# Decoder layer with convolution, gated recurrence, routed experts and gated projection

A Trainium2 kernel in raw Bass, and a series of changes to it. Each change is traced through the code, then its result is given.

The kernel runs one layer over 256 prompt and 8 sample tokens: a dense front whose halves pass through a long convolution and a gated recurrence, a mixing projection added back to `h`, a router over 32 experts, a gated projection and a final normalisation. Weight chunks stream through a 12-slot `ring`, dense results rotate over PSUM banks 0 to 2, and banks 3 to 7 carry transposes, sums and router logits. Tokens are sorted by expert into `xsort`; the main loop takes one 64-column window per expert, stores the results to `y_dram`, and an overflow loop handles experts with more than 64 tokens. The engines run separate instruction streams, and every hand-over between them is a semaphore count. The gpsimd engine then gathers each token's two result rows through `rowix`, and the vector engine adds them to `h` with their weights.

## The inputs

The reference program's inputs, by name, type and shape:

~~~text
x_prompt: float32 [1, 256, 2048]
x_sample: float32 [8, 1, 2048]
state_conf_conv: float32 [1, 8, 30, 1024]
state_lru_conv: float32 [1, 8, 3, 1024]
state_lru_h: float32 [1, 8, 1024]
p_prompt: float32 [1, 1, 256, 256]
p_sample: float32 [1, 8, 1, 256]
norm1_g: float32 [1, 2048]
w_in: float32 [1, 2048, 4096]
b_in: float32 [1, 4096]
conf_dw_w: float32 [1, 31, 1024]
conf_dw_b: float32 [1, 1024]
conf_ln_g: float32 [1, 1024]
conf_ln_b: float32 [1, 1024]
lru_conv_w: float32 [1, 4, 1024]
lru_conv_b: float32 [1, 1024]
lru_wa: float32 [1, 8, 128, 128]
lru_ba: float32 [1, 8, 128]
lru_wx: float32 [1, 8, 128, 128]
lru_bx: float32 [1, 8, 128]
lru_lambda: float32 [1, 1024]
w_out: float32 [1, 2048, 2048]
norm2_g: float32 [1, 2048]
w_grp: float32 [1, 2048, 4]
b_grp: float32 [1, 4]
w_rt: float32 [1, 2048, 32]
b_rt: float32 [1, 32]
w_gate: float32 [1, 32, 2048, 512]
w_up: float32 [1, 32, 2048, 512]
w_down: float32 [1, 32, 512, 2048]
ple_norm_g: float32 [1, 2048]
w_ple: float32 [1, 256, 2048]
w_pg: float32 [1, 2048, 2048]
b_pg: float32 [1, 2048]
final_g: float32 [2048]
~~~

## The kernel

This version passes the check below. Parts that the changes do not touch are left out, as marked.

~~~python
import numpy as np
import concourse.bass as bass
from concourse import mybir
from concourse.alu_op_type import AluOpType as ALU
ACT = mybir.ActivationFunctionType
F32 = mybir.dt.float32
I32 = mybir.dt.int32
U32 = mybir.dt.uint32
AX = mybir.AxisListType.X
D = 2048
SEQ = 256
NB = 8
TOK = SEQ + NB
DC = 1024
CK = 31
LK = 4
E = 32
NG = 4
EG = E // NG
F = D // 4
DP = 256
EPS = 1e-6
P = 128
KD = D // P
TC = DC // P
ROWS = [P, P, NB]
NS = 12
CH_IN = 32
CH_OUT = 16
CH_PLE = 2
CH_FRONT = CH_IN + CH_OUT + CH_PLE
CH_EXP = 12
CH_PG0 = CH_FRONT + E * CH_EXP
WIN = 64
NSLOT = 2 * TOK
XW = NSLOT + WIN
HALF = NSLOT // 2
YROWS = -(-2 * XW // (2 * P)) * 2 * P
MAX_OVER = NSLOT // WIN
V_CW = 0
V_N1, V_PN, V_BIN, V_BPG, V_DWB, V_LNG, V_LNB = 248, 264, 280, 312, 328, 336, 344
V_LW, V_LB, V_BA, V_BX, V_LAM, V_H0 = 352, 384, 392, 400, 408, 416
NV = 480
GROUP_COL = [0, 256, 512, 768, 2048, 2560, 3072, 3584]
UW = CK - 1 + TOK
LW = LK - 1 + TOK
CT_IN, CT_OUT, CT_PLE, CT_PG = 0, 32, 48, 64
def build(nc, a, o):
    top = [((nc.sbuf_base + 31) // 32) * 32]
    def region(size):
        at = top[0]
        top[0] += size
        assert top[0] <= nc.sbuf_usable_end, (top[0], nc.sbuf_usable_end)
        return at
    def place(name, shape, dt, at):
        return nc.alloc_sbuf_tensor_at(name, shape, dt, offset=at)
    def sem(name):
        return nc.alloc_semaphore(name)
    r_ring = region(NS * 8192)
    r_h = region(3 * 8192)
    r_big = region(KD * XW * 4)
    r_xs = region(3 * 8192)
    r_xt = region(KD * TOK * 4)
    r_const = region(10616)
    ring = place("ring", [P, NS, D], F32, r_ring)
    h = place("h", [P, 3, D], F32, r_h)
    U = place("U", [P, TC, UW], F32, r_big)
    at = r_big + TC * UW * 4
    mix = place("mix", [P, KD, TOK], F32, at)
    stage = place("stage", [P, 2, DC], F32, at)
    lstage = place("lstage", [P, DC], F32, at + 8192)
    vrow = place("vrow", [P, 5, P], F32, at + 12288)
    ptmp = place("ptmp", [P, 240], F32, at + 14848)
    at += KD * TOK * 4
    L = place("L", [P, TC, LW], F32, at)
    at += TC * LW * 4
    wr = place("wr", [P, KD, NG + E], F32, at)
    at += KD * (NG + E) * 4
    br = place("br", [P, NG + E], F32, at)
    at += 160
    htail = place("htail", [P, TC, NB + 1], F32, at)
    at += 288
    assert at <= r_big + KD * XW * 4
    sdump2 = place("sdump2", [P, 512], F32, r_big + 4 * 8192)
    xsort = place("xsort", [P, KD, XW], F32, r_big)
    g0 = place("g0", [P, 3, D], F32, r_big)
    hg = place("hg", [P, 3, D], F32, r_big)
    fing = place("fing", [P, D], F32, r_big + 3 * 8192)
    xdump = place("xdump", [P, 2, D], F32, r_xs)
    sdump = place("sdump", [P, 512], F32, r_xs + 12288)
# ... lines 91 to 95 left out
    R = place("R", [P, 4, TOK], F32, r_xs + 16640)
    I = place("I", [P, 2, TOK], F32, r_xs + 20864)
# ... lines 98 to 104 left out
    iota = place("iota", [P, NSLOT], F32, r_xt + 6336)
    rxT = place("rxT", [P, 3, TOK], F32, r_xt + 13632)
    prow = place("prow", [P, 3, DP], F32, r_xt + 8448)
    pT = place("pT", [P, 2, TOK], F32, r_xt + 11520)
    xwin = place("xwin", [P, KD, WIN], F32, r_xt)
    ysb = place("ysb", [P, 2, D // 2], F32, r_xt + 4096)
    hid = place("hid", [P, 4, WIN], F32, r_xt + 12288)
    sgl = place("sgl", [P, F], F32, r_xt + 13312)
    at = r_const
    ident = place("ident", [P, P], F32, at)
    ones = place("ones", [P, P], F32, at + 512)
    vT = place("vT", [P, NV], F32, at + 1024)
    T = place("T", [P, 4, TOK], F32, at + 2944)
# ... lines 118 to 133 left out
    def rt(name, shape, dt=F32):
        n = 4
        for s in shape[1:]:
            n *= s
        x = place(name, shape, dt, ra + rsz[0])
        rsz[0] += (n + 31) // 32 * 32
        assert rsz[0] <= 7392
        return x
# ... lines 142 to 159 left out
    asg = rt("asg", [P, 3, E])
    rank = rt("rank", [P, 3, E])
    cnt = rt("cnt", [P, E])
    off = rt("off", [P, E])
    pos = rt("pos", [P, 2, 3])
    rnk = rt("rnk", [P, 2, 3])
    tri = rt("tri", [P, P])
    i32r = rt("i32r", [P, E])
    prod = rt("prod", [P, 3, E])
    over = rt("over", [P, E, 4])
    oidx = rt("oidx", [P, E, 4])
    osel = rt("osel", [P, E, 4])
    opr = rt("opr", [P, E, 4])
    win64 = rt("win64", [P, 4])
    pidx = rt("pidx", [P, 1])
    otab = rt("otab", [P, 2])
    otabi = rt("otabi", [P, 2], I32)
    ps = nc.alloc_psum_tensor("ps", [P, 8, 512], F32)
    y_dram = nc.dram_tensor("y_sorted", (YROWS, D), F32, kind="Internal").ap()
    ov_dram = nc.dram_tensor("over_table", (MAX_OVER, 2), I32, kind="Internal").ap()
    slot_loaded = [sem(f"slot_loaded{i}") for i in range(NS)]
    chunk_used = sem("chunk_used")
    x_loaded = [sem(f"x_loaded{c}") for c in range(3)]
    late_rows = sem("late_rows")
    rows_loaded = sem("rows_loaded")
    gates_loaded = sem("gates_loaded")
    router_loaded = sem("router_loaded")
    p_loaded = sem("p_loaded")
    fing_loaded = sem("fing_loaded")
    consts_ready = sem("consts_ready")
    iotas_ready = sem("iotas_ready")
    act_order = sem("act_order")
    dve_order = sem("dve_order")
    zeros_ready = sem("zeros_ready")
    ms_ready = sem("ms_ready")
    root_ready = sem("root_ready")
    dg_ready = sem("dg_ready")
# ... lines 197 to 287 left out
    def freed(n):
        return n + 1 if n < CT_OUT else n + 1 - KD
    def used(n):
        if n < CH_IN + CH_OUT:
            if n % 4 == 3:
                return acc_full, n + 1
            return chunk_used, 3 * (n // 4) + n % 4 + 1
        if n < CH_FRONT:
            return acc_full, CT_PG
        m = n - CH_PG0
        if m % 4 == 3:
            return acc_full, CT_PG + m + 1
        return chunk_used, 3 * (CH_IN + CH_OUT) // 4 + 6 * E + 3 * (m // 4) + m % 4 + 1
    def used_expert(e, j):
        if j in (6, 7):
            return main["products"], e + 1
        if j == CH_EXP - 1:
            return main["down"], e + 1
        part = j // 2 if j < 8 else j - 5
        return chunk_used, e * 6 + (3 * (CH_IN + CH_OUT) // 4 + part + 1)
    def gate_tail(m):
        return sq[:, m % 2, :]
    def slot(n):
        return n % NS
    def slot_count(n):
        return 16 * sum(2 if m < CH_IN // 2 else 1 for m in range(slot(n), n + 1, NS))
    gate_v = a["w_gate"].rearrange("l e (p k) f -> p (l e) (k f)", k=KD)
    up_v = a["w_up"].rearrange("l e (p k) f -> p (l e) (k f)", k=KD)
    def down_view(e, t):
        return a["w_down"].rearrange("l e (t p) d -> t p (l e) d", p=P)[t, :, bass.ds(e, 1), :]
    def expert_view(e, j):
        if j < 8:
            return (gate_v, up_v)[j % 2][:, bass.ds(e, 1), j // 2 * D:(j // 2 + 1) * D]
        return down_view(e, j - 8)
    @block.sync
    def _(sp):
# ... lines 324 to 339 left out
        for n, (dst, src) in enumerate(row_loads(a, vrow, stage, lstage, g2)):
            if n == N_ROWS:
                for m in range(4):
                    load(m)
            sp.dma_start(dst, src).then_inc(rows_loaded if n < N_ROWS else late_rows, 16)
        for n in range(4, CH_FRONT):
            load(n)
# ... lines 347 to 357 left out
        with sp.If(n_over > 0):
            sp.wait_ge(main["down"], E)
            with sp.Fori(0, n_over) as i:
                e = sp.value_load(ov_dram[bass.ds(i, 1), 0:1], min_val=0, max_val=E - 1)
# ... lines 362 to 368 left out
        for c in (2, 0):
            sp.wait_ge(y_ready, 1 if c == 2 else 2)
            dst = o["y_prompt"][0, c * P:(c + 1) * P, :] if c < 2 else o["y_sample"][:, 0, :]
            sp.dma_start(dst, hg[0:ROWS[c], c, :]).then_inc(out_done, 16)
        sp.wait_ge(out_done, 48)
    @block.gpsimd
    def _(pool):
        pool.memset(ident[:, :], 0.0).then_inc(consts_ready, 1)
        pool.memset(ones[:, :], 1.0).then_inc(consts_ready, 1)
        pool.memset(U[:, :, 0:CK - 1], 0.0).then_inc(consts_ready, 1)
        pool.memset(L[:, :, 0:LK - 1], 0.0).then_inc(consts_ready, 1)
        pool.memset(zeros[:, :], 0.0).then_inc(zeros_ready, 1)
        pool.wait_ge(consts_ready, 4)
        pool.affine_select(out=ident[:, :], in_=ident[:, :], compare_op=ALU.not_equal, fill=1.0,
                           base=0, pattern=[[-1, P]], channel_multiplier=1).then_inc(consts_ready, 1)
        pool.dma_start(o["conf_sample"][0, :, 0:CK - 2, :], a["state_conf_conv"][0, :, 1:CK - 1, :])\
            .then_inc(state_out, 16)
        pool.dma_start(o["lru_sample"][0, :, 0:LK - 2, :], a["state_lru_conv"][0, :, 1:LK - 1, :])\
            .then_inc(state_out, 16)
        pool.wait_ge(acc_full, 8)
        pool.wait_ge(zeros_ready, 1)
        for x in range(2):
            pool.dma_start(y_dram[x * YROWS // 2:(x + 1) * YROWS // 2, :].rearrange("(p r) (a b) -> p (r a) b", p=P, b=512),
                           zeros[:, :].unsqueeze(1).broadcast_to([P, YROWS // P * 2, 512])).then_inc(y_out, 16)
        pool.wait_ge(tail_taken, 1)
        pool.dma_start(o["conf_prompt"][0, 0, :, :], sc_out[0:CK - 1, :]).then_inc(state_out, 16)
        pool.dma_start(o["conf_sample"][0, :, CK - 2, :], sc_out[CK - 1:CK - 1 + NB, :]).then_inc(state_out, 16)
        pool.wait_ge(tail_taken, 2)
        pool.dma_start(o["lru_prompt"][0, 0, :, :], sl_out[0:LK - 1, :]).then_inc(state_out, 16)
        pool.dma_start(o["lru_sample"][0, :, LK - 2, :], sl_out[LK - 1:LK - 1 + NB, :]).then_inc(state_out, 16)
        pool.wait_ge(tail_taken, 3)
        pool.dma_start(o["h_prompt"][0, :, :], sh_out[0:1, :]).then_inc(state_out, 16)
        pool.dma_start(o["h_sample"][0, :, :], sh_out[1:1 + NB, :]).then_inc(state_out, 16)
        pool.memset(tri[:, :], 1.0).then_inc(iotas_ready, 1)
        pool.wait_ge(iotas_ready, 1)
        pool.affine_select(out=tri[:, :], in_=tri[:, :], compare_op=ALU.is_gt, fill=0.0, base=0,
                           pattern=[[1, P]], channel_multiplier=-1).then_inc(iotas_ready, 1)
        pool.iota(i32r[:, :], [[1, E]], base=0, channel_multiplier=0,
                  allow_small_or_imprecise_dtypes=True).then_inc(iotas_ready, 1)
        pool.iota(win64[:, :], [[WIN, 4]], base=WIN, channel_multiplier=0,
                  allow_small_or_imprecise_dtypes=True).then_inc(iotas_ready, 1)
        pool.iota(pidx[:, :], [[0, 1]], base=0, channel_multiplier=1,
                  allow_small_or_imprecise_dtypes=True).then_inc(iotas_ready, 1)
        pool.wait_ge(acc_full, CT_OUT)
        pool.iota(iota[:, :], [[1, NSLOT]], base=0, channel_multiplier=0,
                  allow_small_or_imprecise_dtypes=True).then_inc(iotas_ready, 1)
        pool.dma_start(prow[:, 0:2, :], a["p_prompt"][0, 0].rearrange("(c p) d -> p c d", p=P)).then_inc(p_loaded, 16)
        pool.dma_start(prow[0:NB, 2, :], a["p_sample"][0, :, 0, :]).then_inc(p_loaded, 16)
        pool.wait_ge(table_ready, 1)
        pool.dma_start(ov_dram[:, :], otabi[0:MAX_OVER, :]).then_inc(table_out, 16)
        def rows_of(row):
            return y_dram[bass.ds(row, WIN), :].rearrange("r (h c) -> h r c", h=2)
        with pool.Fori(0, E, 2) as e2:
            for par in range(2):
                start = pool.value_load(offs[0:1, bass.ds(e2 + par, 1)], min_val=0, max_val=NSLOT)
                pool.wait_ge(main["evac"], 2 * (e2 + par) + 2)
                pool.wait_ge(y_out, 16 * (e2 + par + 2))
                pool.dma_start(rows_of(start), ysb[:, par, :]).then_inc(y_out, 16)
        pool.wait_ge(table_out, 16)
        n_over = pool.value_load(offs[0:1, 40:41], min_val=0, max_val=MAX_OVER)
        pool.wait_ge(y_out, 16 * (E + 2))
        with pool.If(n_over > 0):
            pool.sem_inc(over_free, 1)
            with pool.Fori(0, n_over) as i:
                start = pool.value_load(ov_dram[bass.ds(i, 1), 1:2], min_val=0, max_val=NSLOT)
                pool.wait_ge(extra["evac"], 2 * i + 2)
                pool.dma_start(rows_of(start + XW), ysb[:, 0, :]).then_inc(over_out, 16)
                pool.wait_ge(over_out, 16 * (i + 1))
                pool.sem_inc(over_free, 1)
        pool.wait_ge(main["window"], E + 1)
        for c in (2, 0, 1):
            r = ROWS[c]
            for q, g in ((0, g0), (1, g1)):
                pool.indirect_dma_start(g[0:r, c, :], None, y_dram[:, :],
                                        bass.IndirectOffsetOnAxis(ap=rowix[0:r, q, c:c + 1], axis=0))\
                    .then_inc(rows_back[c], 16)
        pool.wait_ge(state_out, 16 * 8)
    @block.tensor
    def _(pe):
        def turn(out, src, r):
            if r == P:
                return pe.transpose(out, src, ident[:, :])
            return pe.matmul(out, src, ident[:, :], start=True, stop=True)
# ... lines 452 to 482 left out
        def turn_states(first):
            if first == 0:
                pe.wait_ge(late_rows, 32)
            for j in range(first, first + 4):
                if j >= 4:
                    pe.wait_ge(state_used, j - 3)
                b = 3 + j % 4
                pe.transpose(ps[:, b, 0:120], stage[0:120, 0, j * P:(j + 1) * P], ident[0:120, 0:120])
                pe.transpose(ps[:, b, 120:240], stage[0:120, 1, j * P:(j + 1) * P], ident[0:120, 0:120])\
                    .then_inc(state_turned, 1)
        def turn_lru_states():
            pe.wait_ge(vec_ready, 1)
            for j in range(TC):
                last = pe.transpose(ps[:, 7, j * 24:(j + 1) * 24], lstage[0:24, j * P:(j + 1) * P], ident[0:24, 0:24])
            last.then_inc(state_turned, 1)
        def turn_x(base, src, ready):
            pe.wait_ge(dg_ready, ready)
            for k in range(KD):
                if k >= 4:
                    if k % 2 == 0:
                        pe.wait_ge(xT_dve, base + k // 2 - 1)
                    else:
                        pe.wait_ge(xT_act, base + k // 2 - 1)
                for c in range(3):
                    r = ROWS[c]
                    last = pe.matmul(ps[:, 3 + k % 4, c * P:c * P + r], src(c, k), dg[0:r, c, 0:r], start=True, stop=True)
                last.then_inc(x_turned, 1)
        turn_x(0, lambda c, k: h[0:ROWS[c], c, k * P:(k + 1) * P], 3)
        def lru_gates(j):
            if j == 0:
                pe.wait_ge(gates_loaded, 32)
            pe.wait_ge(lconv_done, j + 1)
            if j >= 1:
                pe.wait_ge(gates_taken, j)
            pe.matmul(ps[:, 3, 0:TOK], wa[:, j, :], lxc[:, j, :], start=True, stop=True)
            pe.matmul(ps[:, 4, 0:TOK], wx[:, j, :], lxc[:, j, :], start=True, stop=True).then_inc(gates_full, 1)
        def mean():
            pe.wait_ge(conv_done, TC)
            for j in range(TC):
                mm = pe.matmul(ps[:, 6, 0:TOK], ones[:, :], mix[:, j, :], start=(j == 0), stop=(j == TC - 1))
            mm.then_inc(mean_full, 1)
        def var(p):
            pe.wait_ge(sq_ready, 2 * p + 2)
            for j in range(2 * p, 2 * p + 2):
                mm = pe.matmul(ps[:, 7, 0:TOK], ones[:, :], sq[:, j % 2, :], start=(j == 0), stop=(j == TC - 1))
            mm.then_inc(sq_used, 1)
        def wait_xT(k):
            if k % 2 == 0:
                pe.wait_ge(xT_dve, k // 2 + 1)
            else:
                pe.wait_ge(xT_act, k // 2 + 1)
        for n in range(CT_OUT):
            dense(n, 4 * (n // 4), xT, KD, wait_xT if n == 0 else None)
            if n < 2:
                turn_states(4 * n)
# ... lines 538 to 545 left out
        def wait_mix(k):
            if k < TC:
                pe.wait_ge(mixc_ready, k + 1)
            else:
                pe.wait_ge(mixr_ready, k - TC + 1)
        def turn_back(m, base_free):
            pe.wait_ge(hT_ready, m + 1)
            if m >= 2:
                pe.wait_ge(h_added, m - 1)
            for c in range(3):
                r = ROWS[c]
                last = turn(ps[0:r, 3 + m % 2, c * P:(c + 1) * P], hT_tile(m)[:, c * P:c * P + r], r)
            last.then_inc(h_turned, 1)
        def hT_tile(m):
            return hT[:, m % 2, :]
        def turn_tails(which):
            if which:
                pe.wait_ge(tail_taken, which)
            pe.wait_ge(rx_ready, 2 * which + 1)
            for j in range(TC):
                src, r = [(U[:, j, SEQ:UW], CK - 1 + NB), (L[:, j, SEQ:LW], LK - 1 + NB), (htail[:, j, :], 1 + NB)][which]
                last = turn(ps[0:r, 5 + j // 4, (j % 4) * P:(j % 4 + 1) * P], src, r)
            last.then_inc(tail_turned, 1)
        def turn_router(m):
            pe.wait_ge(h_added, m + 1)
            if m:
                pe.wait_ge(rx_ready, m)
            if m in (1, 3, 5):
                pe.wait_ge(tail_taken, m // 2 + 1)
            for c in range(3):
                r = ROWS[c]
                last = pe.transpose(ps[:, 6, c * P:c * P + r], h[0:r, c, m * P:(m + 1) * P], ident[0:r, 0:r])
            last.then_inc(r_turned, 1)
        def logits(m):
            if m == 0:
                pe.wait_ge(router_loaded, 16 * 4)
            pe.wait_ge(rx_ready, m + 1)
            for c in range(3):
                r = ROWS[c]
                mm = pe.matmul(ps[0:r, 7, c * 64:c * 64 + NG + E], rxT[:, m % 3, c * P:c * P + r], wr[:, m, :],
                               start=(m == 0 and c == 0), stop=(m == KD - 1), skip_group_check=True)
            if m == KD - 1:
                mm.then_inc(logits_full, 1)
        for n in range(CT_OUT, CT_PLE):
            m = n - CT_OUT
            dense(n, CH_IN + 4 * (m // 4), mix, KD, wait_mix if m == 0 else None)
            if m >= 1:
                turn_back(m - 1, 0)
            if m >= 3:
                logits(m - 3)
            if m >= 2:
                turn_router(m - 2)
            if m in (2, 4, 6):
                turn_tails(m // 2 - 1)
            if m in (8, 9):
                k = m - 8
                if k == 0:
                    pe.wait_ge(p_loaded, 32)
                    pe.wait_ge(tail_taken, 3)
                else:
                    pe.wait_ge(pT_ready, 1)
                for c in range(3):
                    r = ROWS[c]
                    last = pe.transpose(ps[:, 5, c * P:c * P + r], prow[0:r, c, k * P:(k + 1) * P], ident[0:r, 0:r])
                last.then_inc(p_turned, 1)
        turn_back(KD - 1, 0)
        logits(KD - 3)
        turn_router(KD - 2)
        logits(KD - 2)
        turn_router(KD - 1)
        logits(KD - 1)
        pe.wait_ge(pT_ready, 2)
        for n in range(CT_PLE, CT_PLE + 12):
            dense(n, CH_IN + CH_OUT, pT, 2)
        pe.wait_ge(assigned, 1)
        pe.wait_ge(iotas_ready, 5)
        for c in range(3):
            r = ROWS[c]
            for cc in range(c + 1):
                rr = ROWS[cc]
                pe.matmul(ps[0:r, 6, c * 64:c * 64 + E], ones[0:rr, 0:r] if cc < c else tri[0:r, 0:r],
                          asg[0:rr, cc, :], start=(cc == 0), stop=(cc == c))
        for c in range(3):
            mm = pe.matmul(ps[:, 6, 192:192 + E], ones[0:ROWS[c], :], asg[0:ROWS[c], c, :],
                           start=(c == 0), stop=(c == 2))
        mm.then_inc(ranks_full, 1)
        for n in range(CT_PLE + 12, CT_PG):
            dense(n, CH_IN + CH_OUT, pT, 2)
        pe.wait_ge(onehot_ready, 3)
        m = 0
        for half in range(2):
            for k in range(KD):
                if m >= 2:
                    pe.wait_ge(sort_dve if m % 2 == 0 else sort_act, m // 2)
                for c in range(3):
                    r = ROWS[c]
                    mm = pe.matmul(ps[:, 4 + m % 2, 0:HALF], h[0:r, c, k:D:KD],
                                   onehot[0:r, c, half * HALF:(half + 1) * HALF], start=(c == 0), stop=(c == 2))
# ... lines 644 to 646 left out
        def expert(i, sems, slots, loaded, release_chunks):
            pe.wait_ge(sems["window"], i + 1)
            for j in range(4):
                loaded(2 * j)
                loaded(2 * j + 1)
                for kk in range(4):
                    k = 4 * j + kk
                    for part in range(2):
                        mm = pe.matmul(ps[part * WIN:(part + 1) * WIN, 0, :], xwin[:, k, :],
                                       ring[:, slots[2 * j + part], kk * F:(kk + 1) * F],
                                       start=(k == 0), stop=(k == KD - 1))
                if j < 3 and release_chunks:
                    mm.then_inc(chunk_used, 1)
            mm.then_inc(sems["products"], 1)
            pe.wait_ge(sems["gated"], i + 1)
            for t in range(4):
                mm = pe.matmul(ps[:, 1, t * WIN:(t + 1) * WIN], sgl[WIN:2 * WIN, t * P:(t + 1) * P],
                               ident[WIN:2 * WIN, WIN:2 * WIN], start=True, stop=True)
            mm.then_inc(sems["turned"], 1)
            pe.wait_ge(sems["hid"], i + 1)
            for t in range(4):
                loaded(8 + t)
                for b in range(2):
                    for half in range(2):
                        q = 2 * half + b
                        mm = pe.matmul(ps[half * WIN:(half + 1) * WIN, 2 + b, :], hid[:, t, :],
                                       ring[:, slots[8 + t], q * 512:(q + 1) * 512], start=(t == 0), stop=(t == 3))
                if t < 3 and release_chunks:
                    mm.then_inc(chunk_used, 1)
            mm.then_inc(sems["down"], 1)
        main_slots = [slot(CH_FRONT + j) for j in range(CH_EXP)]
        with pe.Fori(0, E) as e:
            def main_loaded(j):
                pe.wait_ge(slot_loaded[main_slots[j]], e * 16 + slot_count(CH_FRONT + j))
# ... lines 681 to 685 left out
                def over_wait(j):
                    if j == 0:
                        pe.wait_ge(over_loaded, 16 * CH_EXP * (i + 1))
                expert(i, extra, list(range(CH_EXP)), over_wait, False)
        turn_x(8, lambda c, k: h[0:ROWS[c], c, k * P:(k + 1) * P], 6)
        def wait_xT3(k):
            if k % 2 == 0:
                pe.wait_ge(xT_dve, 8 + k // 2 + 1)
            else:
                pe.wait_ge(xT_act, 8 + k // 2 + 1)
        def turn_prod(m):
            pe.wait_ge(prod_ready, m + 1)
            if m >= 2:
                pe.wait_ge(h_added, KD + m - 1)
            for c in range(3):
                r = ROWS[c]
                last = turn(ps[0:r, 3 + m % 2, c * P:(c + 1) * P], pleT[:, m, c * P:c * P + r], r)
            last.then_inc(h_turned, 1)
        for n in range(CT_PG, CT_PG + KD):
            dense(n, CH_PG0 + 4 * ((n - CT_PG) // 4), xT, KD, wait_xT3 if n == CT_PG else None)
            if n > CT_PG:
                turn_prod(n - CT_PG - 1)
        turn_prod(KD - 1)
    @block.scalar
    def _(act):
        order = [0]
        def step(ins):
            order[0] += 1
            ins.then_inc(act_order, 1)
        def link(ins):
            step(ins)
            act.wait_ge(act_order, order[0])
        sums = [0]
        def squares(dst, src, out):
            if sums[0]:
                act.wait_ge(ssq_act, sums[0])
            sums[0] += 1
            act.activation(dst, src, ACT.Square, accum_out=out).then_inc(ssq_act, 1)
# ... lines 724 to 736 left out
        def take_xT(base, gain):
            for k in range(1, KD, 2):
                act.wait_ge(x_turned, 2 * base + k + 1)
                act.activation(xT[:, k, :], ps[:, 3 + k % 4, 0:TOK], ACT.Copy, scale=gain(k)).then_inc(xT_act, 1)
        take_xT(0, lambda k: vT[:, V_N1 + k:V_N1 + k + 1])
        act.wait_ge(x_turned, KD)
# ... lines 743 to 748 left out
        def quarter_squares(q, base, dump):
            act.wait_ge(h_added, base + 4 * q + 4)
            for c in range(3):
                r = ROWS[c]
                squares(dump[0:r, :], h[0:r, c, 512 * q:512 * (q + 1)], sqp[0:r, c, q:q + 1])
        def gates(j):
            act.wait_ge(gates_full, j + 1)
            if j >= 4:
                act.wait_ge(scan_done, 1)
            act.activation(R[:, j % 4, :], ps[:, 3, 0:TOK], ACT.Sigmoid, bias=vT[:, V_BA + j:V_BA + j + 1])
            if j >= 2:
                act.wait_ge(i_used, j - 1)
            act.activation(I[:, j % 2, :], ps[:, 4, 0:TOK], ACT.Sigmoid, bias=vT[:, V_BX + j:V_BX + j + 1])\
                .then_inc(gates_taken, 1)
        def decays(b):
            act.wait_ge(gates_taken, 4 * b + 4)
            act.wait_ge(vec_ready, 2)
            if b:
                act.wait_ge(scan_done, 1)
            else:
                act.wait_ge(y_out, 32)
            for j in range(4):
                act.activation(T[:, j, :], R[:, j, :], ACT.Tanh, scale=negc[:, 4 * b + j:4 * b + j + 1])
            for j in range(4):
                last = act.activation(R[:, j, :], R[:, j, :], ACT.Exp, scale=negc[:, 4 * b + j:4 * b + j + 1])
            last.then_inc(tanh_ready, 1)
            act.wait_ge(z_ready, b + 1)
            act.activation(T[:, :, :], T[:, :, :], ACT.Sqrt, scale=-1.0).then_inc(beta_ready, 1)
        for n in range(CT_OUT):
            g, i = n // 4, n % 4
            col = V_BIN + GROUP_COL[g] // P + (i if g >= 4 else i % 2 + i // 2 * TC)
            bias = vT[:, col:col + 1]
            bank = ps[:, n % 3, 0:TOK]
            act.wait_ge(acc_full, n + 1)
            if g < 4 and i < 2:
                act.activation(U[:, 2 * g + i, CK - 1:], bank, ACT.Identity, bias=bias).then_inc(acc_free, 1)
            elif g < 4:
# ... lines 786 to 789 left out
            elif g in (4, 5):
                act.activation(L[:, n - 16, LK - 1:], bank, ACT.Identity, bias=bias).then_inc(acc_free, 1)
            else:
                t = n - 24
                if t >= 2:
# ... lines 795 to 800 left out
            if n == 27:
                decays(1)
            if 25 <= n < 29:
                p = n - 25
                for j in range(2 * p, 2 * p + 2):
                    act.wait_ge(centred, j + 1)
                    if p:
                        act.wait_ge(sq_used, p)
                    act.activation(sq[:, j % 2, :], mix[:, j, :], ACT.Square).then_inc(sq_ready, 1)
            if n == 30:
                act.wait_ge(var_ready, 1)
                act.activation(I[:, 1, :], I[:, 0, :], ACT.Sqrt).then_inc(sd_ready, 1)
        for j in range(TC):
            act.wait_ge(scaled, j + 1)
            act.activation(mix[:, j, :], mix[:, j, :], ACT.Silu, scale=vT[:, V_LNG + j:V_LNG + j + 1],
                           bias=vT[:, V_LNB + j:V_LNB + j + 1]).then_inc(mixc_ready, 1)
        def take_router(m):
            act.wait_ge(r_turned, m + 1)
            act.activation(rxT[:, m % 3, :], ps[:, 6, 0:TOK], ACT.Copy, scale=g2n[:, m:m + 1]).then_inc(rx_ready, 1)
        for m in range(KD):
            n = CT_OUT + m
            act.wait_ge(acc_full, n + 1)
            if m >= 2:
                act.wait_ge(h_turned, m - 1)
            act.activation(hT[:, m % 2, :], ps[:, n % 3, 0:TOK], ACT.Copy).then_inc(hT_ready, 1)
            if m >= 2:
                take_router(m - 2)
            if m % 4 == 1 and m > 4:
                quarter_squares(m // 4 - 1, 0, sdump)
            if m in (9, 10):
                act.wait_ge(p_turned, m - 8)
                act.activation(pT[:, m - 9, :], ps[:, 5, 0:TOK], ACT.Copy).then_inc(pT_ready, 1)
        take_router(KD - 2)
        take_router(KD - 1)
        quarter_squares(3, 0, sdump)
        act.wait_ge(ms_ready, 2)
        act.activation(ssum[:, 0:3], ssum[:, 0:3], ACT.Sqrt).then_inc(root_ready, 1)
        act.wait_ge(state_out, 16 * 8)
        for m in range(KD):
            n = CT_PLE + m
            if m == 12:
                act.wait_ge(softmax_in, 1)
                act.activation(gex[:, :, :], gex[:, :, :], ACT.Exp)
                act.activation(ex[:, :], ex[:, :], ACT.Exp).then_inc(softmax_out, 1)
            act.wait_ge(acc_full, n + 1)
            act.activation(pleT[:, m, :], ps[:, n % 3, 0:TOK], ACT.Copy).then_inc(acc_free, 1)
        for c in range(3):
            r = ROWS[c]
            act.wait_ge(hot_ready, c + 1)
            act.activation(onehot[0:r, c, :], onehot[0:r, c, :], ACT.Copy, scale=rstd[0:r, c:c + 1]).then_inc(onehot_ready, 1)
        act.wait_ge(pad_ready, 1)
        for m in range(1, 2 * KD, 2):
            half, k = m // KD, m % KD
            act.wait_ge(sort_full, m + 1)
            act.activation(xsort[:, k, half * HALF:(half + 1) * HALF], ps[:, 5, 0:HALF], ACT.Copy,
                           scale=g2[:, k:k + 1]).then_inc(sort_act, 1)
        def expert(i, par, sems):
            act.wait_ge(sems["products"], i + 1)
            act.activation(sgl[WIN:2 * WIN, :], ps[0:WIN, 0, :], ACT.Silu).then_inc(sems["silu"], 1)
            act.wait_ge(sems["down"], i + 1)
            if sems is main:
                act.wait_ge(y_out, (i + 1) * 16)
            act.activation(ysb[:, par, 0:512], ps[:, 2, :], ACT.Copy).then_inc(sems["evac"], 1)
        act.wait_ge(table_ready, 1)
        with act.Fori(0, E, 2) as e2:
            for par in range(2):
                expert(e2 + par, par, main)
        act.wait_ge(table_out, 16)
        n_over = act.value_load(offs[0:1, 40:41], min_val=0, max_val=MAX_OVER)
# ... lines 870 to 873 left out
        for n, c in enumerate((2, 0, 1)):
            r = ROWS[c]
            act.wait_ge(h2_ready, n + 1)
            squares(g0[0:r, c, :], h[0:r, c, :], ssum[0:r, c:c + 1])
# ... lines 878 to 893 left out
        act.wait_ge(dg_ready, 7)
        act.activation(hg[:, 1, :], hg[:, 1, :], ACT.Copy, scale=rstd[:, 1:2]).then_inc(y_act, 1)
        act.wait_ge(y_act, 1)
        act.dma_start(o["y_prompt"][0, P:2 * P, :], hg[:, 1, :]).then_inc(out_done, 16)
    @block.vector
    def _(dve):
        order = [0]
        def step(ins):
            order[0] += 1
            ins.then_inc(dve_order, 1)
            return order[0]
        def link(ins):
            dve.wait_ge(dve_order, step(ins))
        def stt(out, in0, s, in1, op0, op1):
            return dve.scalar_tensor_tensor(out=out, in0=in0, scalar=s, in1=in1, op0=op0, op1=op1)
        def inverse_rms(n):
            dve.tensor_scalar(ssum[:, 0:3], ssum[:, 0:3], 1.0 / D, EPS, ALU.mult, ALU.add).then_inc(ms_ready, 1)
            dve.wait_ge(root_ready, n)
            return dve.reciprocal(rstd[:, 0:3], ssum[:, 0:3])
        def diagonals():
            for c in range(3):
                r = ROWS[c]
                dve.tensor_scalar(dg[0:r, c, 0:r], ident[0:r, 0:r], rstd[0:r, c:c + 1], None, ALU.mult)\
                    .then_inc(dg_ready, 1)
# ... lines 918 to 929 left out
        def take_xT(base, gain):
            for k in range(0, KD, 2):
                dve.wait_ge(x_turned, 2 * base + k + 1)
                dve.tensor_scalar(xT[:, k, :], ps[:, 3 + k % 4, 0:TOK], gain(k), None, ALU.mult).then_inc(xT_dve, 1)
# ... lines 934 to 990 left out
        def lconv(j):
            dve.wait_ge(acc_free, 16 + j + 1)
            for t in range(LK):
                w = vT[:, V_LW + t * TC + j:V_LW + t * TC + j + 1]
                if t == 0:
                    link(dve.tensor_scalar(lxc[:, j, 0:SEQ], L[:, j, 0:SEQ], w, vT[:, V_LB + j:V_LB + j + 1],
                                           ALU.mult, ALU.add))
                else:
                    link(stt(lxc[:, j, 0:SEQ], L[:, j, t:t + SEQ], w, lxc[:, j, 0:SEQ], ALU.mult, ALU.add))
            stt(lxc[:, j, SEQ:TOK], L[:, j, LW - NB:LW], w, plru[:, j, :], ALU.mult, ALU.add).then_inc(lconv_done, 1)
        def gated(j):
            dve.wait_ge(gates_taken, j + 1)
            dve.tensor_tensor(lxc[:, j, :], lxc[:, j, :], I[:, j % 2, :], ALU.mult).then_inc(i_used, 1)
# ... lines 1004 to 1025 left out
        def gelu_mul(j):
            dve.wait_ge(acc_free, 24 + j + 1)
            dve.tensor_tensor(mix[:, TC + j, :], mix[:, TC + j, :], gate_buf[j % 2][:, :], ALU.mult)\
                .then_inc(mixr_ready, 1)
# ... lines 1030 to 1055 left out
        def add_back(m, base):
            dve.wait_ge(h_turned, base + m + 1)
            b = ps[:, 3 + m % 2, :]
            cols = slice(m * P, (m + 1) * P)
            dve.tensor_tensor(h[:, 0:2, cols], h[:, 0:2, cols], b[:, 0:2 * P].rearrange("p (c d) -> p c d", c=2), ALU.add)
            dve.tensor_tensor(h[0:NB, 2, cols], h[0:NB, 2, cols], b[0:NB, 2 * P:3 * P], ALU.add).then_inc(h_added, 1)
        for m in range(KD):
            add_back(m, 0)
            if m in (2, 4, 6):
                w = m // 2 - 1
                dst, r = [(sc_out, CK - 1 + NB), (sl_out, LK - 1 + NB), (sh_out, 1 + NB)][w]
                dve.wait_ge(tail_turned, w + 1)
                dve.tensor_copy(dst[0:r, :].rearrange("p (a b) -> p a b", a=2), ps[0:r, 5:7, :]).then_inc(tail_taken, 1)
        dve.wait_ge(h_added, KD)
        dve.memset(logit[:, :, :], 0.0)
# ... lines 1071 to 1139 left out
        link(dve.tensor_tensor(wts[:, 1, :], wts[:, 0, :], ex[:, :], ALU.mult))
        link(dve.tensor_scalar(rnk[:, :, :], rnk[:, :, :], float(WIN), float(XW), ALU.is_ge, ALU.mult))
        link(dve.tensor_tensor(rowix[:, :, :], pos[:, :, :], rnk[:, :, :], ALU.add))
        link(dve.tensor_copy(offs[0:1, 0:E], off[0:1, :]))
        link(dve.memset(offs[0:1, E:E + 1], NSLOT))
        cb = cnt[:, :].unsqueeze(2).broadcast_to([P, E, 4])
        wb = win64[:, :].unsqueeze(1).broadcast_to([P, E, 4])
        link(dve.tensor_tensor(over[:, :, :], cb, wb, ALU.is_gt))
        ov = over[:, :, :].rearrange("p e c -> p (e c)")
# ... lines 1149 to 1153 left out
        link(dve.tensor_tensor(osel[:, :, :], osel[:, :, :], over[:, :, :], ALU.mult))
        link(dve.tensor_tensor(opr[:, :, :], osel[:, :, :], i32r[:, :].unsqueeze(2).broadcast_to([P, E, 4]), ALU.mult))
        link(dve.tensor_reduce(otab[:, 0:1], opr[:, :, :].rearrange("p e c -> p (e c)"), AX, ALU.add))
        link(dve.tensor_tensor(opr[:, :, :], off[:, :].unsqueeze(2).broadcast_to([P, E, 4]), wb, ALU.add))
        link(dve.tensor_tensor(opr[:, :, :], opr[:, :, :], osel[:, :, :], ALU.mult))
        link(dve.tensor_reduce(otab[:, 1:2], opr[:, :, :].rearrange("p e c -> p (e c)"), AX, ALU.add))
        dve.tensor_copy(otabi[:, :], otab[:, :]).then_inc(table_ready, 1)
        dve.memset(xsort[:, :, NSLOT:XW], 0.0).then_inc(pad_ready, 1)
        for m in range(0, 2 * KD, 2):
            half, k = m // KD, m % KD
# ... lines 1164 to 1169 left out
        dve.wait_ge(acc_full, CT_PG)
        def take_window(start, window):
            dve.tensor_copy(xwin[:, :, :], xsort[:, :, bass.ds(start, WIN)]).then_inc(window, 1)
        def expert(i, sems):
            dve.wait_ge(sems["silu"], i + 1)
            dve.tensor_tensor(sgl[WIN:2 * WIN, :], sgl[WIN:2 * WIN, :], ps[WIN:2 * WIN, 0, :], ALU.mult)\
                .then_inc(sems["gated"], 1)
            dve.wait_ge(sems["turned"], i + 1)
            dve.tensor_copy(hid[:, :, :].rearrange("p t w -> p (t w)"), ps[:, 1, 0:4 * WIN]).then_inc(sems["hid"], 1)
        def take_results(i, par, sems):
            dve.wait_ge(sems["down"], i + 1)
            if sems is main:
                dve.wait_ge(y_out, (i + 1) * 16)
            dve.tensor_copy(ysb[:, par, 512:1024], ps[:, 3, :]).then_inc(sems["evac"], 1)
        take_window(0, main["window"])
        with dve.Fori(0, E, 2) as e2:
            for par in range(2):
                expert(e2 + par, main)
                start = dve.value_load(offs[0:1, bass.ds(e2 + par + 1, 1)], min_val=0, max_val=NSLOT)
                take_window(start, main["window"])
                take_results(e2 + par, par, main)
        dve.wait_ge(table_out, 16)
        n_over = dve.value_load(offs[0:1, 40:41], min_val=0, max_val=MAX_OVER)
        with dve.If(n_over > 0):
            dve.wait_ge(main["window"], E + 1)
            dve.wait_ge(main["down"], E)
            with dve.Fori(0, n_over) as i:
                start = dve.value_load(ov_dram[bass.ds(i, 1), 1:2], min_val=0, max_val=NSLOT)
                take_window(start, extra["window"])
                expert(i, extra)
                take_results(i, 0, extra)
        for c in (2, 0, 1):
            r = ROWS[c]
            dve.wait_ge(rows_back[c], 32)
            link(stt(h[0:r, c, :], g0[0:r, c, :], wts[0:r, 0, c:c + 1], h[0:r, c, :], ALU.mult, ALU.add))
            stt(h[0:r, c, :], g1[0:r, c, :], wts[0:r, 1, c:c + 1], h[0:r, c, :], ALU.mult, ALU.add).then_inc(h2_ready, 1)
        dve.wait_ge(ssq_act, 2 + 12 + 3)
        link(inverse_rms(3))
        diagonals()
        take_xT(8, lambda k: vT[:, V_PN + k:V_PN + k + 1])
        dve.wait_ge(fing_loaded, 16)
        def final_gain(q):
            cols = slice(512 * q, 512 * (q + 1))
            dve.wait_ge(h_added, KD + 4 * q + 4)
            dve.tensor_tensor(hg[:, 0:2, cols], h[:, 0:2, cols], fing[:, cols].unsqueeze(1).broadcast_to([P, 2, 512]),
                              ALU.mult)
            link(dve.tensor_tensor(hg[0:NB, 2, cols], h[0:NB, 2, cols], fing[0:NB, cols], ALU.mult))
        for m in range(KD):
            dve.wait_ge(acc_free, freed(CT_PG + m))
            dve.tensor_tensor(pleT[:, m, :], pleT[:, m, :], gate_tail(m), ALU.mult).then_inc(prod_ready, 1)
            if m:
                add_back(m - 1, KD)
            if m and m % 4 == 0:
                final_gain(m // 4 - 1)
        add_back(KD - 1, KD)
# ... lines 1225 to 1229 left out
        for c in (2, 0):
            r = ROWS[c]
            dve.tensor_scalar(hg[0:r, c, :], hg[0:r, c, :], rstd[0:r, c:c + 1], None, ALU.mult).then_inc(y_ready, 1)
    block.__exit__(None, None, None)
N_ROWS = 17
def row_loads(a, vrow, stage, lstage, g2):
    def rows(x):
        return x.rearrange("l (r p) -> (l r) p", p=P)
# ... lines 1238 to 1255 left out
INPUTS = ["x_prompt", "x_sample", "state_conf_conv", "state_lru_conv", "state_lru_h", "p_prompt", "p_sample",
# ... lines 1257 to 1259 left out
OUTPUTS = [("y_prompt", (1, SEQ, D)), ("y_sample", (NB, 1, D)), ("conf_prompt", (1, 1, CK - 1, DC)),
           ("conf_sample", (1, NB, CK - 1, DC)), ("lru_prompt", (1, 1, LK - 1, DC)),
           ("lru_sample", (1, NB, LK - 1, DC)), ("h_prompt", (1, 1, DC)), ("h_sample", (1, NB, DC))]
def kernel(**inputs):
# ... lines 1264 to 1269 left out
    for name in INPUTS:
        x = _np.ascontiguousarray(inputs[name])
        arrays[f"in_{name}_dram"] = x
        a[name] = nc.dram_tensor(f"in_{name}_dram", x.shape, _mybir.dt.from_np(x.dtype), kind="ExternalInput").ap()
    for name, shape in OUTPUTS:
        o[name] = nc.dram_tensor(f"out_{name}_dram", shape, _mybir.dt.float32, kind="ExternalOutput").ap()
# ... lines 1276 to 1279 left out
~~~

## The check

Each version is built for the chip and then run in the instruction-level simulator with its race detector on. The run must end, and the outputs must be finite and agree with the reference within bounds. A version can fail by a data race (a PSUM bank conflict among them), a semaphore race, a deadlock, NaN or inf, wrong values, a read of memory that it has not written, or a refusal by the build. The simulator fills memory that was never written with NaN and refuses most reads of bytes that still belong to an earlier tile.

## Change 1, to the kernel above

~~~diff
--- before.py
+++ after.py
@@ -1191,10 +1191,9 @@
         dve.wait_ge(table_out, 16)
         n_over = dve.value_load(offs[0:1, 40:41], min_val=0, max_val=MAX_OVER)
         with dve.If(n_over > 0):
-            dve.wait_ge(main["window"], E + 1)
-            dve.wait_ge(main["down"], E)
             with dve.Fori(0, n_over) as i:
                 start = dve.value_load(ov_dram[bass.ds(i, 1), 1:2], min_val=0, max_val=NSLOT)
+                dve.wait_ge(main["down"], E)
                 take_window(start, extra["window"])
                 expert(i, extra)
                 take_results(i, 0, extra)
~~~

The change drops the vector engine's wait on `main["window"]` before the overflow loop and moves its wait on `main["down"]` inside that loop, just before `take_window`. Two things are to be checked: whether the main loop's last write of `xwin` is ordered before the first overflow write of it, and whether `main["down"]` at `E` covers every main-loop read of `xwin` by the tensor engine.

`take_window` is a `dve.tensor_copy`, so the vector engine alone writes `xwin`. It runs once before the main loop and 32 times inside it. The 33rd copy is read by no expert, because the tensor engine waits on `sems["window"]` only up to 32. In program order that copy is followed by the copy in `take_results`, then by the first overflow `take_window`. In program order one follows the other, and the Trainium skill's page "PSUM — Partial Sum Buffer" states that the vector queue is strict FIFO, but the vector engine no longer waits for the completion of the earlier write; the second write is issued only if some expert has more than 64 tokens.

The tensor engine reads `xwin[:, k, :]` only in the product matmuls. `mm.then_inc(sems["down"], 1)` sits later in the same `expert` body, and matmuls complete in program order. One increment per expert makes `main["down"]` at 32 cover all 32 experts' reads.

Overflow experts count on `extra["down"]`, so the moved wait meets a standing 32 on every trip. Between overflow trips, `take_results(i, 0, extra)` waits for `extra["down"]` at `i + 1` before `xwin` is rewritten.

Verdict: it passes the check.

Result: the version passed the check.

## Change 2, on top of change 1

~~~diff
--- before.py
+++ after.py
@@ -35,7 +35,7 @@
 NSLOT = 2 * TOK
 XW = NSLOT + WIN
 HALF = NSLOT // 2
-YROWS = -(-2 * XW // (2 * P)) * 2 * P
+FILL = -(-(XW + WIN) // (2 * P)) * 2 * P
 MAX_OVER = NSLOT // WIN
 V_CW = 0
 V_N1, V_PN, V_BIN, V_BPG, V_DWB, V_LNG, V_LNB = 248, 264, 280, 312, 328, 336, 344
@@ -175,7 +175,7 @@
     otab = rt("otab", [P, 2])
     otabi = rt("otabi", [P, 2], I32)
     ps = nc.alloc_psum_tensor("ps", [P, 8, 512], F32)
-    y_dram = nc.dram_tensor("y_sorted", (YROWS, D), F32, kind="Internal").ap()
+    y_dram = nc.dram_tensor("y_sorted", (2 * XW, D), F32, kind="Internal").ap()
     ov_dram = nc.dram_tensor("over_table", (MAX_OVER, 2), I32, kind="Internal").ap()
     slot_loaded = [sem(f"slot_loaded{i}") for i in range(NS)]
     chunk_used = sem("chunk_used")
@@ -388,8 +388,9 @@
         pool.wait_ge(acc_full, 8)
         pool.wait_ge(zeros_ready, 1)
         for x in range(2):
-            pool.dma_start(y_dram[x * YROWS // 2:(x + 1) * YROWS // 2, :].rearrange("(p r) (a b) -> p (r a) b", p=P, b=512),
-                           zeros[:, :].unsqueeze(1).broadcast_to([P, YROWS // P * 2, 512])).then_inc(y_out, 16)
+            pool.dma_start(y_dram[2 * XW - FILL + x * FILL // 2:2 * XW - FILL + (x + 1) * FILL // 2, :]
+                          .rearrange("(p r) (a b) -> p (r a) b", p=P, b=512),
+                          zeros[:, :].unsqueeze(1).broadcast_to([P, FILL // P * 2, 512])).then_inc(y_out, 16)
         pool.wait_ge(tail_taken, 1)
         pool.dma_start(o["conf_prompt"][0, 0, :, :], sc_out[0:CK - 1, :]).then_inc(state_out, 16)
         pool.dma_start(o["conf_sample"][0, :, CK - 2, :], sc_out[CK - 1:CK - 1 + NB, :]).then_inc(state_out, 16)
@@ -561,7 +562,6 @@
         def turn_tails(which):
             if which:
                 pe.wait_ge(tail_taken, which)
-            pe.wait_ge(rx_ready, 2 * which + 1)
             for j in range(TC):
                 src, r = [(U[:, j, SEQ:UW], CK - 1 + NB), (L[:, j, SEQ:LW], LK - 1 + NB), (htail[:, j, :], 1 + NB)][which]
                 last = turn(ps[0:r, 5 + j // 4, (j % 4) * P:(j % 4 + 1) * P], src, r)
@@ -570,11 +570,9 @@
             pe.wait_ge(h_added, m + 1)
             if m:
                 pe.wait_ge(rx_ready, m)
-            if m in (1, 3, 5):
-                pe.wait_ge(tail_taken, m // 2 + 1)
             for c in range(3):
                 r = ROWS[c]
-                last = pe.transpose(ps[:, 6, c * P:c * P + r], h[0:r, c, m * P:(m + 1) * P], ident[0:r, 0:r])
+                last = pe.transpose(ps[:, 7, 224 + c * P:224 + c * P + r], h[0:r, c, m * P:(m + 1) * P], ident[0:r, 0:r])
             last.then_inc(r_turned, 1)
         def logits(m):
             if m == 0:
@@ -583,7 +581,7 @@
             for c in range(3):
                 r = ROWS[c]
                 mm = pe.matmul(ps[0:r, 7, c * 64:c * 64 + NG + E], rxT[:, m % 3, c * P:c * P + r], wr[:, m, :],
-                               start=(m == 0 and c == 0), stop=(m == KD - 1), skip_group_check=True)
+                               start=(m == 0), stop=(m == KD - 1), skip_group_check=True)
             if m == KD - 1:
                 mm.then_inc(logits_full, 1)
         for n in range(CT_OUT, CT_PLE):
@@ -597,16 +595,13 @@
                 turn_router(m - 2)
             if m in (2, 4, 6):
                 turn_tails(m // 2 - 1)
-            if m in (8, 9):
-                k = m - 8
-                if k == 0:
-                    pe.wait_ge(p_loaded, 32)
-                    pe.wait_ge(tail_taken, 3)
-                else:
-                    pe.wait_ge(pT_ready, 1)
-                for c in range(3):
-                    r = ROWS[c]
-                    last = pe.transpose(ps[:, 5, c * P:c * P + r], prow[0:r, c, k * P:(k + 1) * P], ident[0:r, 0:r])
+            if m == 8:
+                pe.wait_ge(p_loaded, 32)
+                pe.wait_ge(tail_taken, 3)
+                for k in range(2):
+                    for c in range(3):
+                        r = ROWS[c]
+                        last = pe.transpose(ps[:, 5 + k, c * P:c * P + r], prow[0:r, c, k * P:(k + 1) * P], ident[0:r, 0:r])
                 last.then_inc(p_turned, 1)
         turn_back(KD - 1, 0)
         logits(KD - 3)
@@ -816,7 +811,7 @@
                            bias=vT[:, V_LNB + j:V_LNB + j + 1]).then_inc(mixc_ready, 1)
         def take_router(m):
             act.wait_ge(r_turned, m + 1)
-            act.activation(rxT[:, m % 3, :], ps[:, 6, 0:TOK], ACT.Copy, scale=g2n[:, m:m + 1]).then_inc(rx_ready, 1)
+            act.activation(rxT[:, m % 3, :], ps[:, 7, 224:224 + TOK], ACT.Copy, scale=g2n[:, m:m + 1]).then_inc(rx_ready, 1)
         for m in range(KD):
             n = CT_OUT + m
             act.wait_ge(acc_full, n + 1)
@@ -827,9 +822,10 @@
                 take_router(m - 2)
             if m % 4 == 1 and m > 4:
                 quarter_squares(m // 4 - 1, 0, sdump)
-            if m in (9, 10):
-                act.wait_ge(p_turned, m - 8)
-                act.activation(pT[:, m - 9, :], ps[:, 5, 0:TOK], ACT.Copy).then_inc(pT_ready, 1)
+            if m == 9:
+                act.wait_ge(p_turned, 1)
+                for k in range(2):
+                    act.activation(pT[:, k, :], ps[:, 5 + k, 0:TOK], ACT.Copy).then_inc(pT_ready, 1)
         take_router(KD - 2)
         take_router(KD - 1)
         quarter_squares(3, 0, sdump)
~~~

The change shrinks `y_dram` and its zero fill, moves the `turn_router` transposes to bank 7, gives each token group's first `logits` matmul a start, and regroups waits and `prow` transposes. Two things are to be checked: whether every `logits` partial sum survives all starts issued in bank 7, and whether the remaining waits order all uses of banks 5 and 6.

`logits` sums 16 products per token group in bank 7, in columns 0–35, 64–99 and 128–163. `turn_router` now writes columns 224–487 of that bank on all 128 partitions. The tensor stream places `turn_router(k + 1)` between `logits(k)` and `logits(k + 1)`. All 16 calls reuse the same columns and each must replace the previous data, so each transpose is a start. The Trainium skill's page "PSUM — Partial Sum Buffer" says that a start clears the written bits of the whole 2 KiB bank in every quadrant written.

Each `turn_router` thus clears the bits under the partial sums, and the next `logits` overwrites them. After `turn_router(15)`, `logits(15)` leaves only features 1920–2047 of the 2048. `start=(m == 0)` is a second fault: it strikes earlier, inside `logits(0)`, but costs only `m == 0` products, which the transposes discard anyway.

In banks 5 and 6, later tail turns and the `prow` transposes wait on `tail_taken`, the copies on `p_turned`, and the rank matmuls follow `pT_ready` at 2. Those are ordered. Prompt and sample tokens alike are routed by wrong logits.

Verdict: it gives wrong values.

Result: the version gave wrong values.

~~~text
output 0 (1, 256, 2048): relative error 6.804e-01 (under 2e-2 is asked for); farthest at (0, 2, 1782): -21.496784210205078 for 3.7237112522125244
output 1 (8, 1, 2048): relative error 9.109e-01 (under 2e-2 is asked for); farthest at (5, 0, 1325): -14.371517181396484 for 7.132680892944336
output 2 (1, 1, 30, 1024): relative error 3.063e-06 (under 2e-2 is asked for); farthest at (0, 0, 11, 1001): -12.390388488769531 for -12.39046573638916
output 3 (1, 8, 30, 1024): relative error 3.129e-06 (under 2e-2 is asked for); farthest at (0, 6, 29, 774): 10.651798248291016 for 10.65187931060791
output 4 (1, 1, 3, 1024): relative error 3.727e-06 (under 2e-2 is asked for); farthest at (0, 0, 0, 102): -10.801545143127441 for -10.801614761352539
[cut]
~~~

## Change 3, on top of change 1

~~~diff
--- before.py
+++ after.py
@@ -35,7 +35,7 @@
 NSLOT = 2 * TOK
 XW = NSLOT + WIN
 HALF = NSLOT // 2
-YROWS = -(-2 * XW // (2 * P)) * 2 * P
+FILL = -(-(XW + WIN) // (2 * P)) * 2 * P
 MAX_OVER = NSLOT // WIN
 V_CW = 0
 V_N1, V_PN, V_BIN, V_BPG, V_DWB, V_LNG, V_LNB = 248, 264, 280, 312, 328, 336, 344
@@ -175,7 +175,7 @@
     otab = rt("otab", [P, 2])
     otabi = rt("otabi", [P, 2], I32)
     ps = nc.alloc_psum_tensor("ps", [P, 8, 512], F32)
-    y_dram = nc.dram_tensor("y_sorted", (YROWS, D), F32, kind="Internal").ap()
+    y_dram = nc.dram_tensor("y_sorted", (2 * XW, D), F32, kind="Internal").ap()
     ov_dram = nc.dram_tensor("over_table", (MAX_OVER, 2), I32, kind="Internal").ap()
     slot_loaded = [sem(f"slot_loaded{i}") for i in range(NS)]
     chunk_used = sem("chunk_used")
@@ -388,8 +388,9 @@
         pool.wait_ge(acc_full, 8)
         pool.wait_ge(zeros_ready, 1)
         for x in range(2):
-            pool.dma_start(y_dram[x * YROWS // 2:(x + 1) * YROWS // 2, :].rearrange("(p r) (a b) -> p (r a) b", p=P, b=512),
-                           zeros[:, :].unsqueeze(1).broadcast_to([P, YROWS // P * 2, 512])).then_inc(y_out, 16)
+            pool.dma_start(y_dram[2 * XW - FILL + x * FILL // 2:2 * XW - FILL + (x + 1) * FILL // 2, :]
+                          .rearrange("(p r) (a b) -> p (r a) b", p=P, b=512),
+                          zeros[:, :].unsqueeze(1).broadcast_to([P, FILL // P * 2, 512])).then_inc(y_out, 16)
         pool.wait_ge(tail_taken, 1)
         pool.dma_start(o["conf_prompt"][0, 0, :, :], sc_out[0:CK - 1, :]).then_inc(state_out, 16)
         pool.dma_start(o["conf_sample"][0, :, CK - 2, :], sc_out[CK - 1:CK - 1 + NB, :]).then_inc(state_out, 16)
~~~

The change sizes `y_dram` at `2 * XW` rows and zero-fills only its last `FILL` rows instead of all of them. Two things are to be checked: whether every row gathered through `rowix` has been written by the fill or by a window store, and whether the fill stays inside `y_dram` and lands before any window store that overlaps it.

`rowix` is `pos`, plus `XW` = 592 where `rnk` is at least `WIN` = 64. A row with rank below 64 lies in its expert's main window, 64 rows from `offs[e]`, and that expert's store writes it. For higher ranks, `over` compares `cnt` with 64, 128, 192 and 256, and `otab` holds `off` plus that multiple, so an overflow store at `start + XW` writes the row. Every gathered row has a store, also below row 416, where nothing is filled now.

`FILL` is 656 rounded up to 768, and `y_dram` has 1184 rows. The two fills cover rows 416–799 and 800–1183. Each has 384 rows, viewed as 128 × 12 × 512, which matches `FILL // P * 2` = 12 in the source. The largest `start`, 528, gives an overflow window ending at row 1183, still inside.

Each fill adds 16 to `y_out`. Expert 0's store waits for 32, which needs the full count of both fills, and each later store waits for 16 more. The overflow loop follows the wait for `16 * (E + 2)`, so no fill lands over a result.

Verdict: it passes the check.

Result: the version passed the check.

## Change 4, on top of change 3

~~~diff
--- before.py
+++ after.py
@@ -584,7 +584,7 @@
             for c in range(3):
                 r = ROWS[c]
                 mm = pe.matmul(ps[0:r, 7, c * 64:c * 64 + NG + E], rxT[:, m % 3, c * P:c * P + r], wr[:, m, :],
-                               start=(m == 0 and c == 0), stop=(m == KD - 1), skip_group_check=True)
+                               start=(m == 0), stop=(m == KD - 1), skip_group_check=True)
             if m == KD - 1:
                 mm.then_inc(logits_full, 1)
         for n in range(CT_OUT, CT_PLE):
~~~

The change sets the start flag on the `m == 0` matmul of all three token groups in `logits`, where only the `c == 0` group's had it. Two things are to be checked: whether each group's `m == 0` product in bank 7 is still accumulated onto after the other groups' starts, and whether no group's sum includes what `var` left in that bank.

At `m == 0` the three matmuls write bank 7: group 0 on 128 partitions at columns 0–35, group 1 on 128 at 64–99, group 2 on 8 at 128–163. All three now carry a start. The Trainium skill's page "PSUM — Partial Sum Buffer" says that a start clears the written bits of the whole bank in each 32-partition quadrant it writes, leaving the data. Group 1's start clears group 0's bits on all partitions. Group 2's start clears partitions 0–31 for groups 0 and 1.

At `m == 1` nothing carries a start, and a matmul overwrites where the bit is clear. Group 0 loses its first product for tokens 0–127, and group 1 loses it on partitions 0–31, tokens 128–159. Their sums cover 15 of the 16 feature chunks. Group 1's other partitions and group 2 add correctly.

`var` left sums in columns 0–263 with their bits set. Every group's first product overwrites them under a start, so none enters a logit. The damage is the lost chunk: 160 prompt tokens are routed by incomplete logits and `y_prompt` is wrong, while the sample tokens keep theirs.

Verdict: it gives wrong values.

Result: the version gave wrong values.

~~~text
output 0 (1, 256, 2048): relative error 2.735e-01 (under 2e-2 is asked for); farthest at (0, 69, 27): -5.9232306480407715 for 14.95170783996582
output 1 (8, 1, 2048): relative error 8.491e-06 (under 2e-2 is asked for); farthest at (2, 0, 887): -5.404964447021484 for -5.40455436706543
output 2 (1, 1, 30, 1024): relative error 3.063e-06 (under 2e-2 is asked for); farthest at (0, 0, 11, 1001): -12.390388488769531 for -12.39046573638916
output 3 (1, 8, 30, 1024): relative error 3.129e-06 (under 2e-2 is asked for); farthest at (0, 6, 29, 774): 10.651798248291016 for 10.65187931060791
output 4 (1, 1, 3, 1024): relative error 3.727e-06 (under 2e-2 is asked for); farthest at (0, 0, 0, 102): -10.801545143127441 for -10.801614761352539
[cut]
~~~
